# Retention rotary embedding: paired half-head tile layout with elementwise rotation in place of a rotation matmul, and split-contraction score matmuls

A Trainium2 kernel in raw Bass, reviewed for correctness before it was run.

## The reference

~~~python
import jax
import jax.numpy as jnp
from jax import lax
import numpy as np
D_MODEL = 1024
BATCH = 1
SEQ = 256
DEPTH = 2
HGRN_HEADS = 4
HGRN_DIM = 128
HGRN_WIDTH = HGRN_HEADS * HGRN_DIM
RET_HEADS = 4
RET_DIM = 128
RET_WIDTH = RET_HEADS * RET_DIM
SWA_Q_HEADS = 8
SWA_KV_HEADS = 2
SWA_DIM = 64
SWA_Q_WIDTH = SWA_Q_HEADS * SWA_DIM
SWA_KV_WIDTH = SWA_KV_HEADS * SWA_DIM
WINDOW = 128
SWA_BLOCK = 128
N_BRANCHES = 3
CHUNK = 64
ROPE_THETA = 10000.0
N_MEM = 256
X_HEADS = 4
X_DIM = D_MODEL // X_HEADS
PEER_HEADS = 8
PEER_N_KEYS = 128
PEER_N_EXPERTS = PEER_N_KEYS * PEER_N_KEYS
PEER_TOPK = 16
PEER_QDIM = 256
PEER_HALF = PEER_QDIM // 2
PEER_TOK_BLOCK = 128
EPS = 1e-6
NEG_BIG = -1e30
TINY = 1e-30
IN_SIZES = (HGRN_WIDTH,) * 4 + (RET_WIDTH,) * 4 + (SWA_Q_WIDTH, SWA_KV_WIDTH, SWA_KV_WIDTH, N_BRANCHES * D_MODEL)
IN_COLS = int(sum(IN_SIZES))
IN_SPLITS = tuple(int(c) for c in np.cumsum(IN_SIZES)[:-1])
kernel_name = 'hybrid_hgrn2_retnet_swa_peer'
def rmsnorm(x, g):
    xf = x.astype(jnp.float32)
    y = xf * lax.rsqrt(jnp.mean(xf * xf, axis=-1, keepdims=True) + EPS)
    if g is not None:
        y = y * g.astype(jnp.float32)
    return y.astype(x.dtype)
def rope(a, pos, inv_freq):
    ang = pos.astype(jnp.float32)[:, :, None, None] * inv_freq
    cos, sin = jnp.cos(ang), jnp.sin(ang)
    a1, a2 = jnp.split(a.astype(jnp.float32), 2, axis=-1)
    return jnp.concatenate([a1 * cos - a2 * sin, a2 * cos + a1 * sin], axis=-1).astype(a.dtype)
def split_heads(a, n):
    return a.reshape(a.shape[0], a.shape[1], n, -1)
def bhtd(a):
    return jnp.swapaxes(a, 1, 2)
def to_chunks(a):
    b, h, t, d = a.shape
    return jnp.moveaxis(a.reshape(b, h, t // CHUNK, CHUNK, d), 2, 0)
def from_chunks(a):
    n, b, h, c, d = a.shape
    return jnp.moveaxis(a, 0, 2).reshape(b, h, n * c, d)
def hgrn2_chunkwise(q, k, v, log_f):
    f32 = jnp.float32
    b, h, t, dk = q.shape
    dv = v.shape[-1]
    causal = jnp.tril(jnp.ones((CHUNK, CHUNK), dtype=bool))[:, :, None]
    def step(state, inp):
        qc, kc, vc, gc = inp
        cum = jnp.cumsum(gc, axis=2)
        o_inter = jnp.einsum('bhtk,bhkv->bhtv', qc * jnp.exp(cum), state)
        rel = jnp.where(causal, cum[:, :, :, None, :] - cum[:, :, None, :, :], NEG_BIG)
        scores = jnp.einsum('bhtk,bhsk,bhtsk->bhts', qc, kc, jnp.exp(rel))
        o = o_inter + jnp.einsum('bhts,bhsv->bhtv', scores, vc)
        last = cum[:, :, -1:, :]
        state = jnp.exp(last[:, :, 0, :, None]) * state + jnp.einsum('bhsk,bhsv->bhkv', kc * jnp.exp(last - cum), vc)
        return state, o
    s0 = jnp.zeros((b, h, dk, dv), f32)
    xs = tuple(to_chunks(a.astype(f32)) for a in (q, k, v, log_f))
    _, o = lax.scan(step, s0, xs)
    return from_chunks(o).astype(q.dtype)
def retention_chunkwise(q, k, v, log_gamma):
    f32 = jnp.float32
    b, h, t, dk = q.shape
    dv = v.shape[-1]
    idx = jnp.arange(CHUNK, dtype=f32)
    rel = idx[:, None] - idx[None, :]
    decay = jnp.exp(jnp.where(rel >= 0, log_gamma[:, None, None] * rel, NEG_BIG))
    q_decay = jnp.exp(log_gamma[:, None] * (idx + 1.0))[:, :, None]
    k_decay = jnp.exp(log_gamma[:, None] * (CHUNK - 1.0 - idx))[:, :, None]
    c_decay = jnp.exp(log_gamma * CHUNK)[:, None, None]
    def step(state, inp):
        qc, kc, vc = inp
        o_inter = jnp.einsum('bhtk,bhkv->bhtv', qc, state) * q_decay
        scores = jnp.einsum('bhtk,bhsk->bhts', qc, kc) * decay
        o = o_inter + jnp.einsum('bhts,bhsv->bhtv', scores, vc)
        state = c_decay * state + jnp.einsum('bhsk,bhsv->bhkv', kc * k_decay, vc)
        return state, o
    s0 = jnp.zeros((b, h, dk, dv), f32)
    xs = tuple(to_chunks(a.astype(f32)) for a in (q, k, v))
    _, o = lax.scan(step, s0, xs)
    return from_chunks(o).astype(q.dtype)
def swa_sink_attention(q, k, v, sinks):
    f32 = jnp.float32
    b, hq, t, dh = q.shape
    hkv = k.shape[1]
    g = hq // hkv
    nb = t // SWA_BLOCK
    qb = q.reshape(b, hkv, g, nb, SWA_BLOCK, dh)
    def band(a):
        ab = a.reshape(b, hkv, nb, SWA_BLOCK, dh)
        prev = jnp.pad(ab, ((0, 0), (0, 0), (1, 0), (0, 0), (0, 0)))[:, :, :-1]
        return jnp.concatenate([prev, ab], axis=3)
    kw, vw = band(k), band(v)
    s = jnp.einsum('bhgnqd,bhnkd->bhgnqk', qb, kw).astype(f32) * (dh ** -0.5)
    qi = jnp.arange(SWA_BLOCK)[:, None] + SWA_BLOCK
    ki = jnp.arange(2 * SWA_BLOCK)[None, :]
    rel = qi - ki
    in_window = (rel >= 0) & (rel < WINDOW)
    has_prev = (jnp.arange(nb) > 0)[:, None, None] | (ki >= SWA_BLOCK)[None]
    s = jnp.where(in_window[None] & has_prev, s, NEG_BIG)
    sink = sinks.astype(f32).reshape(1, hkv, g, 1, 1, 1)
    m = jnp.maximum(jnp.max(s, axis=-1, keepdims=True), sink)
    p = jnp.exp(s - m)
    denom = jnp.sum(p, axis=-1, keepdims=True) + jnp.exp(sink - m)
    o = jnp.einsum('bhgnqk,bhnkd->bhgnqd', p / denom, vw.astype(f32))
    return o.reshape(b, hq, t, dh).astype(q.dtype)
def memory_cross_attention(h, m, wq, wk, wv, wo):
    b, t, d = h.shape
    nm = m.shape[1]
    q = (h @ wq).reshape(b, t, X_HEADS, X_DIM)
    k = (m @ wk).reshape(b, nm, X_HEADS, X_DIM)
    v = (m @ wv).reshape(b, nm, X_HEADS, X_DIM)
    s = jnp.einsum('bthd,bmhd->bhtm', q, k).astype(jnp.float32) * (X_DIM ** -0.5)
    p = jax.nn.softmax(s, axis=-1)
    o = jnp.einsum('bhtm,bmhd->bthd', p, v.astype(jnp.float32)).reshape(b, t, d).astype(h.dtype)
    return o @ wo
def peer_ffn(h, wq, sub_keys, u_tab, v_tab):
    f32 = jnp.float32
    b, t, d = h.shape
    q = (h @ wq).reshape(b, t, PEER_HEADS, 2, PEER_HALF)
    s = jnp.einsum('bthpd,phnd->bthpn', q, sub_keys).astype(f32)
    sv, si = lax.top_k(s, PEER_TOPK)
    cand = (sv[..., 0, :, None] + sv[..., 1, None, :]).reshape(b, t, PEER_HEADS, PEER_TOPK * PEER_TOPK)
    cv, ci = lax.top_k(cand, PEER_TOPK)
    e1 = jnp.take_along_axis(si[..., 0, :], ci // PEER_TOPK, axis=-1)
    e2 = jnp.take_along_axis(si[..., 1, :], ci % PEER_TOPK, axis=-1)
    n_blk = (b * t) // PEER_TOK_BLOCK
    n_sel = PEER_HEADS * PEER_TOPK
    idx = (e1 * PEER_N_KEYS + e2).reshape(n_blk, PEER_TOK_BLOCK, n_sel)
    gate = jax.nn.softmax(cv, axis=-1).reshape(n_blk, PEER_TOK_BLOCK, n_sel)
    hb = h.reshape(n_blk, PEER_TOK_BLOCK, d)
    def block(args):
        hh, ii, gg = args
        act = jax.nn.gelu(jnp.einsum('td,ted->te', hh, u_tab[ii]).astype(f32), approximate=False)
        return jnp.einsum('te,ted->td', gg * act, v_tab[ii].astype(f32)).astype(hh.dtype)
    return lax.map(block, (hb, idx, gate)).reshape(b, t, d)
def setup_inputs(seed: int = 0) -> dict:
    key = jax.random.key(seed)
    ks = jax.random.split(key, 24)
    f32 = jnp.float32
    nrm = lambda k, shape, scale: jax.random.normal(k, shape, f32) * scale
    gain = lambda k, shape: 1.0 + 0.02 * jax.random.normal(k, shape, f32)
    offset = jax.random.randint(ks[2], (BATCH, 1), 0, 4096, dtype=jnp.int32)
    positions = offset + jnp.arange(SEQ, dtype=jnp.int32)[None, :]
    return {
        'x': nrm(ks[0], (BATCH, SEQ, D_MODEL), 1.0),
        'mem': nrm(ks[1], (BATCH, N_MEM, D_MODEL), 1.0),
        'positions': positions,
        'ln_mix': gain(ks[3], (DEPTH, D_MODEL)),
        'w_in': nrm(ks[4], (DEPTH, D_MODEL, IN_COLS), D_MODEL ** -0.5),
        'lb_param': nrm(ks[5], (DEPTH, HGRN_WIDTH), 1.0),
        'hgrn_norm': gain(ks[6], (DEPTH, HGRN_WIDTH)),
        'swa_sinks': nrm(ks[7], (DEPTH, SWA_Q_HEADS), 0.5),
        'w_br_hgrn': nrm(ks[8], (DEPTH, HGRN_WIDTH, D_MODEL), HGRN_WIDTH ** -0.5),
        'w_br_ret': nrm(ks[9], (DEPTH, RET_WIDTH, D_MODEL), RET_WIDTH ** -0.5),
        'w_br_swa': nrm(ks[10], (DEPTH, SWA_Q_WIDTH, D_MODEL), SWA_Q_WIDTH ** -0.5),
        'w_out': nrm(ks[11], (DEPTH, D_MODEL, D_MODEL), D_MODEL ** -0.5),
        'ln_xq': gain(ks[12], (DEPTH, D_MODEL)),
        'ln_xkv': gain(ks[13], (DEPTH, D_MODEL)),
        'w_xq': nrm(ks[14], (DEPTH, D_MODEL, D_MODEL), D_MODEL ** -0.5),
        'w_xk': nrm(ks[15], (DEPTH, D_MODEL, D_MODEL), D_MODEL ** -0.5),
        'w_xv': nrm(ks[16], (DEPTH, D_MODEL, D_MODEL), D_MODEL ** -0.5),
        'w_xo': nrm(ks[17], (DEPTH, D_MODEL, D_MODEL), D_MODEL ** -0.5),
        'ln_ffn': gain(ks[18], (DEPTH, D_MODEL)),
        'peer_wq': nrm(ks[19], (DEPTH, D_MODEL, PEER_HEADS * PEER_QDIM), D_MODEL ** -0.5),
        'peer_keys': nrm(ks[20], (DEPTH, 2, PEER_HEADS, PEER_N_KEYS, PEER_HALF), PEER_HALF ** -0.5),
        'peer_u': nrm(ks[21], (DEPTH, PEER_N_EXPERTS, D_MODEL), D_MODEL ** -0.5),
        'peer_v': nrm(ks[22], (DEPTH, PEER_N_EXPERTS, D_MODEL), PEER_HEADS ** -0.5),
        'ln_final': gain(ks[23], (D_MODEL,)),
    }
def reference(x, mem, positions, ln_mix, w_in, lb_param, hgrn_norm, swa_sinks, w_br_hgrn, w_br_ret, w_br_swa, w_out, ln_xq, ln_xkv, w_xq, w_xk, w_xv, w_xo, ln_ffn, peer_wq, peer_keys, peer_u, peer_v, ln_final):
    f32 = jnp.float32
    b, t, d = x.shape
    swa_inv_freq = ROPE_THETA ** (-jnp.arange(0, SWA_DIM, 2, dtype=f32) / SWA_DIM)
    ret_inv_freq = ROPE_THETA ** (-jnp.linspace(0.0, 1.0, RET_DIM // 2, dtype=f32))
    log_gamma = jnp.log(1.0 - 2.0 ** (-5.0 - jnp.arange(RET_HEADS, dtype=f32)))
    lb_sm = jax.nn.softmax(lb_param.astype(f32), axis=0)
    lower = jnp.cumsum(lb_sm, axis=0) - lb_sm[0]
    for l in range(DEPTH):
        h = rmsnorm(x, ln_mix[l])
        (hq, hf, hi, hg, rq, rk, rv, rg, sq, sk, sv, gate_logits) = jnp.split(h @ w_in[l], IN_SPLITS, axis=-1)
        lb = lower[l]
        z = hf.astype(f32)
        f_gate = lb + (1.0 - lb) * jax.nn.sigmoid(z)
        log_f = jnp.log(jnp.maximum(f_gate, TINY))
        k_in = (1.0 - lb) * jax.nn.sigmoid(-z)
        qa = bhtd(split_heads(jax.nn.silu(hq), HGRN_HEADS)) * (HGRN_DIM ** -0.5)
        oa = hgrn2_chunkwise(qa, bhtd(split_heads(k_in, HGRN_HEADS)), bhtd(split_heads(hi, HGRN_HEADS)), bhtd(split_heads(log_f, HGRN_HEADS)))
        oa = rmsnorm(bhtd(oa).reshape(b, t, HGRN_WIDTH), hgrn_norm[l]) * jax.nn.silu(hg)
        y_a = oa @ w_br_hgrn[l]
        qb = bhtd(rope(split_heads(rq, RET_HEADS), positions, ret_inv_freq))
        kb = bhtd(rope(split_heads(rk, RET_HEADS), positions, ret_inv_freq)) * (RET_DIM ** -0.5)
        ob = retention_chunkwise(qb, kb, bhtd(split_heads(rv, RET_HEADS)), log_gamma)
        ob = rmsnorm(bhtd(ob), None).reshape(b, t, RET_WIDTH) * jax.nn.silu(rg)
        y_b = ob @ w_br_ret[l]
        qc = bhtd(rope(split_heads(sq, SWA_Q_HEADS), positions, swa_inv_freq))
        kc = bhtd(rope(split_heads(sk, SWA_KV_HEADS), positions, swa_inv_freq))
        oc = swa_sink_attention(qc, kc, bhtd(split_heads(sv, SWA_KV_HEADS)), swa_sinks[l])
        y_c = bhtd(oc).reshape(b, t, SWA_Q_WIDTH) @ w_br_swa[l]
        gates = jax.nn.sigmoid(gate_logits.reshape(b, t, N_BRANCHES, d))
        mixed = gates[:, :, 0] * y_a + gates[:, :, 1] * y_b + gates[:, :, 2] * y_c
        x = x + mixed @ w_out[l]
        x = x + memory_cross_attention(rmsnorm(x, ln_xq[l]), rmsnorm(mem, ln_xkv[l]), w_xq[l], w_xk[l], w_xv[l], w_xo[l])
        x = x + peer_ffn(rmsnorm(x, ln_ffn[l]), peer_wq[l], peer_keys[l], peer_u[l], peer_v[l])
    return rmsnorm(x, ln_final)
_drawn_inputs = setup_inputs
def setup_inputs(seed=0):
    import zlib
    import numpy as np
    out = dict(_drawn_inputs(seed))
    spreads = {}
    factors = {'swa_sinks': 4.165, 'ln_xq': 3.651, 'ln_xkv': 3.042, 'ln_final': 2.904}
    for name, (base, spread) in spreads.items():
        noise = np.random.default_rng([zlib.crc32(name.encode()), seed]).standard_normal(out[name].shape)
        drawn = base * np.exp(spread * noise) if base else spread * noise
        out[name] = jnp.asarray(drawn.astype(out[name].dtype))
    for name, factor in factors.items():
        out[name] = (out[name] * factor).astype(out[name].dtype)
    return out
~~~

## The kernel before

This version passed the check below.

Parts that the change does not touch are left out, as marked.

~~~python
from contextlib import ExitStack
import numpy as np
import concourse.bass as bass
from concourse import mybir
ALU = mybir.AluOpType
ACT = mybir.ActivationFunctionType
AX = mybir.AxisListType
F32 = mybir.dt.float32
F32R = mybir.dt.float32r
BF16 = mybir.dt.bfloat16
I32 = mybir.dt.int32
U32 = mybir.dt.uint32
P = 128
D = 1024
KC = D // P
T = 256
NT = T // P
DEPTH = 2
EPS = 1e-6
TINY = 1e-30
NEG_BIG = -1e30
HEADS = 4
SWA_DIM = 64
N_MEM = 256
XH = 4
PH = 8
TOPK = 16
NK = 128
SLOTS = 4
AHEAD = 96
BATCH = 4
CHUNK = 16
CHUNKS = T // CHUNK
BATCHES = T // BATCH
GB = 8
PURE = 8
HEAD = 4
CANDS = HEAD * TOPK + (TOPK - HEAD) * HEAD
MIXED = 2
ALONE = PURE * SLOTS + 2
WOVEN = 28
TURN = 2 * AHEAD - NK
G_RQ, G_RK, G_RV, G_RG, G_SQ, G_SKV, G_HF, G_HQ, G_HI, G_HG = range(10)
G_GATE = 10
G_BR0, G_LATE, G_BR1, G_BR2 = 15, 16, 17, 18
G_BR = (G_BR0, G_BR1, G_BR2)
G_OUT, G_XK, G_XQ, G_XV, G_XO = 19, 21, 23, 25, 27
G_WQ = 29
G_AHEAD = 33
G_MAIN = G_AHEAD + AHEAD // SLOTS
N_MAIN = (NK - AHEAD) // 2
G_TAIL = G_MAIN + N_MAIN
N_TAIL = AHEAD // SLOTS
GROUPS = G_TAIL + N_TAIL
T_RQ, T_RV, T_RG, T_SQ, T_SKV, T_HF, T_HQ, T_HI, T_HG, T_GATE = 0, 8, 10, 14, 18, 20, 24, 28, 30, 34
T_LATE = 58
T_BR = (54, 62, 66)
T_OUT, T_XK, T_XQ, T_XV, T_XO, T_WQ, TILES = 70, 78, 86, 94, 98, 106, 122
P_RV, P_HI, P_XV, PAIRS = 0, 1, 2, 4
SQUARES = KC + KC + KC // 2
GATES_OF = (0, KC, 2 * KC)
HALF, QUARTER = 64, 32
LEVELS = (0, 1, 2, 4, 8, 16, 32, 64, 128)
def lay_constants():
    f = np.float32
    lin = np.arange(64, dtype=f) * (f(1) / f(63))
    lin[-1] = 1
    ret = (10000.0 ** (-lin.astype(np.float64))).astype(f)
    swa = (10000.0 ** (-np.arange(0, SWA_DIM, 2) / SWA_DIM)).astype(f)
    freq = np.stack([np.tile(ret, 2), np.tile(swa, 4)], 1)
    def rotation(dim):
        r = np.zeros((P, P), f)
        for p in range(P):
            half = (p % dim) < dim // 2
            r[p + dim // 2 if half else p - dim // 2, p] = -1.0 if half else 1.0
        return r
    rot = np.stack([rotation(P), rotation(SWA_DIM)], 1)
    s = np.arange(P)[:, None]
    t = np.arange(P)[None, :]
    gamma = np.log(1.0 - 2.0 ** (-5.0 - np.arange(HEADS)))
    decay = np.zeros((P, HEADS, 3 * P))
    for h in range(HEADS):
        decay[:, h, 0:P] = np.where(t >= s, np.exp(gamma[h] * (t - s)), 0)
        decay[:, h, P:2 * P] = np.exp(gamma[h] * (t + P - s))
        decay[:, h, 2 * P:] = decay[:, h, 0:P]
    decay *= P ** -0.5
    level = np.zeros((P, 6, HALF // 2), np.int32)
    for i, m in enumerate(LEVELS[1:7]):
        n = max(2 * m, QUARTER)
        early = s % n
        late = np.arange(n)[np.arange(n) // m % 2 == 1][None, :]
        level[:, i, 0:n // 2] = (early // (2 * m) == late // (2 * m)) & ((early // m) % 2 == 0)
# ... lines 93 to 96 left out
    return {
        "c_freq": freq, "c_rot": rot, "c_decay": decay.astype(f), "c_level": level, "c_window": window,
        "c_ident": np.eye(P, dtype=f), "c_iota": np.broadcast_to(np.arange(P, dtype=f), (P, P)).copy(),
    }
def build(nc, a):
    ctx = ExitStack()
    with ctx:
        def sb(name, shape, dt=F32):
            return ctx.enter_context(nc.sbuf_tensor(name, shape, dt))
        sems = {}
        def sem(name):
            if name not in sems:
                sems[name] = ctx.enter_context(nc.semaphore(name))
# ... lines 110 to 115 left out
        with nc.sbuf_tensor("o_r", [P, 6144], F32R) as o_r:
# ... lines 117 to 140 left out
        with nc.sbuf_tensor("arena_r", [P, 27392], F32R) as arena_r:
# ... lines 142 to 153 left out
        rq = part(0, HEADS, T)
        rk = part(1024, HEADS, T)
        rtmp = part(2048, HEADS, T)
        st = part(3072, HEADS, 3 * P)
        rv = part(4608, NT, 512)
        rg = part(5632, HEADS, T)
        rgs = part(6656, HEADS, T)
        hf = part(7680, HEADS, T)
        hq = part(8704, HEADS, T)
        hi = part(9728, NT, 512)
        hg = part(10752, HEADS, T)
        wqk = part(11776, 5, T)
        wv = part(14336, NT, P)
        gates = part(14592, 24, T)
        sv_cols = part(20480, T)
        decay = part(20736, HEADS, 3 * P)
        st_own = part(3072, HEADS * NT, P)
        st_across = part(4096, HEADS, P)
        level_mask = part(22272, 6, HALF // 2, dt=I32)
        window = part(23168, 3 * P)
        cosb = part(23552, 2, T)
        sinb = part(24064, 2, T)
        ang = part(2304, T)
        red = part(2816, T)
        posi = part(2816, T, dt=I32)
        rot = part(24576, 2, P)
        rrms = rq
        wp = st
        wpt = part(0, 4, 3 * P)
        cum = part(4608, 4 * T)
        kin = part(5632, 4 * T)
        hgs = rgs
        qin = part(13056, 4 * T)
        left = part(0, 4 * T)
        right = part(1024, 4 * T)
        operands = ((left, right), (part(7680, 4 * T), part(8704, 4 * T)))
        span = part(2048, 4 * T)
        ends = part(11776, T)
        small_f = part(8704, 4 * T)
        hgo = part(2048, HEADS, T)
        square = part(14592, KC, T)
# ... lines 195 to 228 left out
        branch_r = [part(0, 3, HEADS, T, of=o_r), part(3072, 3, HEADS, T, of=o_r)]
        mn_r = [part(0, KC, N_MEM, of=o_r), part(2048, KC, N_MEM, of=o_r)]
        xo_r = mn_r
        wide_r = part(0, 2, KC, T, of=o_r)
        u_r = [part(0, KC, T, of=o_r), part(2048, KC, T, of=o_r)]
        v_r = [part(6144, KC, T, of=arena_r), part(8192, KC, T, of=arena_r)]
        hr = [h_r[:, 0], h_r[:, 1]]
        gated_r = [part(0, 2, T, of=o_r), part(512, 2, T, of=o_r)]
        bank = ctx.enter_context(nc.psum_tensor("banks", [P, 8, 512], F32))
        four = bank[:, 0:4, :]
        rinv_p = bank[:, 7, 0:T]
        fold = bank[:, 7, 0:T]
        turn = bank[:, 7, T:2 * T]
        posf = bank[:, 6, 0:T]
        red_p = bank[:, 6, T:2 * T]
        best_p = bank[:, 2, 0:2 * P].rearrange("p (h s k) -> p h s k", h=PH, s=2)
        idx_p = bank[:, 2, 2 * P:4 * P].rearrange("p (h s k) -> p h s k", h=PH, s=2)
        place_p = bank[:, 3, 0:3 * P].rearrange("p (n k) -> p n k", n=3)
        iota_p = bank[:, 3, 3 * P:3 * P + TOPK]
        top_p = bank[:, 3, 3 * P + TOPK:3 * P + 2 * TOPK]
        def pair_of(b):
            return bank[:, b, :].rearrange("p (c t) -> p c t", c=2)
        mixed_2 = part(1024, 2, T)
        mixed = [mixed_2 if s == 2 else bank[:, s, :].rearrange("p (c t) -> p c t", c=2) for s in range(SLOTS)]
        mixed_end = [bank[:, 7 if s == 2 else s, :].rearrange("p (c t) -> p c t", c=2) for s in range(SLOTS)]
        def pview(b, banks, pattern, **k):
            return bank[:, b:b + banks, :].rearrange("p b n -> p (b n)").rearrange(pattern, **k)
        def tile_out(n):
            return bank[:, 4 + n % 2, 0:T]
        cum_p = pview(0, 2, "p n -> p n")
        span_p = pview(6, 2, "p n -> p n")
        def late_scores(i):
            n = max(2 * LEVELS[i], QUARTER)
            return bank[:, 2 + i % 2, 0:4 * n].rearrange("p (j b m) -> p j b m", j=HEADS * NT, m=LEVELS[i])
        def level_rows(i):
            n = max(2 * LEVELS[i], QUARTER)
            return [slice(p0, p0 + n) for p0 in range(0, P, n)]
        def row_sum(t):
            return bank[:, 2 * t:2 * t + 2, :].rearrange("p b n -> p (b n)")
# ... lines 268 to 271 left out
        def batches_of(q):
            n = BATCHES // MIXED
            return range(min(n, q * n // (WOVEN - 1)), min(n, (q + 1) * n // (WOVEN - 1)))
        def bc(ap, axis, n):
            s = list(ap.shape)
            s.insert(axis, n)
# ... lines 278 to 284 left out
        def _(sp):
# ... lines 286 to 294 left out
            for dst, src in ((freq[:, :], a["c_freq"]), (ident[:, :], a["c_ident"]), (iota_f[:, :], a["c_iota"])):
                sp.dma_start(dst, src).then_inc(sem("consts"), 16)
            load(0, 2)
            load(0, 3)
# ... lines 299 to 350 left out
        N_CONST = 3 * 16
# ... lines 352 to 362 left out
        def _(pe):
# ... lines 364 to 367 left out
            for s in range(SLOTS):
                pe.sem_inc(sem(f"slot{s}_used"), 1)
            def rms_sums(src, chunks, ready, at, out):
                pe.wait_ge(ready, at)
                for k in range(chunks):
# ... lines 373 to 386 left out
            def folded_sum(n):
                pe.wait_ge(sem("tiles_folded"), n + 1)
                pe.matmul(bank[:, 6, 0:T], ones[:, :], square[:, 0, :], start=True, stop=True).then_inc(sem("summed"), 1)
            for l in range(DEPTH):
                def ev(name, n=1, per=1):
# ... lines 392 to 396 left out
                def bank_free(n):
                    pe.wait_ge(sem("bank_free"), l * TILES + n + 1)
                def all_free(n):
                    pe.wait_ge(sem("bank_free"), l * TILES + n + 2)
                def product3(out, lhs, rhs, first, last):
# ... lines 402 to 404 left out
                def weights(s, k):
                    return [w[:, s, k * P:(k + 1) * P] for w in (w_hi, w_lo)]
                def feature_tile(g, s, n, src, norm=None, pairs=None, parts=None):
                    wait_tile(g, s)
                    bank_free(n)
# ... lines 410 to 417 left out
                    m.then_inc(sem(f"slot{s}_used"), 1)
                def wide_tile(g, s, n, src, pairs=None):
                    wait_tile(g, s)
                    bank_free(n)
# ... lines 422 to 427 left out
                    m.then_inc(sem(f"slot{s}_used"), 1)
                def token_group(g, n, src):
                    for s in range(SLOTS):
                        wait_tile(g, s)
                        for t in range(NT):
                            if s == 0:
                                bank_free(n + t)
                            for c in range(2):
                                k = 2 * s + c
                                m = product3(bank[:, 4 + t, :], [v[:, k, t * P:(t + 1) * P] for v in src],
                                             [w[:, s, c * 512:(c + 1) * 512] for w in (w_hi, w_lo)], k == 0, k == KC - 1)
                            if t:
                                m.then_inc(sem(f"slot{s}_used"), 1)
                            elif s == SLOTS - 1:
                                m.then_inc(sem("token_half"), 1)
                def group(g, n, tile, src):
                    for s in range(SLOTS):
                        tile(g, s, n + s, src)
                def groups(g0, count, n0, tile, src):
                    settle()
                    with pe.Fori(0, count) as i:
                        group(g0 + i, n0 + i * SLOTS, tile, src)
                settle()
                for t in range(2 * SLOTS):
                    feature_tile(G_RQ + t // SLOTS, t % SLOTS, T_RQ + t, u_r, parts=None if t else "u_ready")
                    if t == 0:
                        folded_pairs(l) if l else rms_pairs(0, 0)
                        pe.wait_ge(sem("consts"), N_CONST)
                ev("p_ready", SLOTS, 3 * SLOTS)
                ev("rope_tables", 32, 32)
                for n, src in enumerate((rq, rk)):
                    for j in range(2):
                        all_free(T_RQ + (HEADS if n == 0 else HEADS + 2 * j + 2))
                        m = pe.matmul(bank[:, 2 * n + j, :], rot[:, 0, :], src[:, 2 * j:2 * j + 2, :],
                                      start=True, stop=True)
                    m.then_inc(sem("ret_rotated"), 1)
                token_group(G_RV, T_RV, hr)
                group(G_RG, T_RG, feature_tile, hr)
                ev("ret_roped")
                for hd in range(HEADS):
                    pe.matmul(bank[:, hd, 0:2 * P], rk[:, hd, 0:P], rq[:, hd, :], start=True, stop=True)
                    m = pe.matmul(bank[:, hd, 2 * P:3 * P], rk[:, hd, P:T], rq[:, hd, P:T], start=True, stop=True)
                m.then_inc(sem("ret_scored"), 1)
                group(G_SQ, T_SQ, feature_tile, hr)
                for s in range(2):
                    feature_tile(G_SKV, s, T_SKV + s, hr)
                for s in range(2, SLOTS):
                    wait_tile(G_SKV, s)
                    pe.sem_inc(sem(f"slot{s}_used"), 1)
                def retained(hd):
                    return [st[:, hd, n * P:(n + 1) * P] for n in range(3)]
                def recurrent(hd):
                    return st_own[:, NT * hd, :], st_across[:, hd, :], st_own[:, NT * hd + 1, :]
                def weighted(values, scores, out0):
                    for hd in range(HEADS):
                        o = pview(out0, 2, "p (h t) -> p h t", h=HEADS)[:, hd, :]
                        v = values[:, :, hd * P:(hd + 1) * P]
                        first, across, second = scores(hd)
                        pe.matmul(o[:, 0:P], v[:, 0, :], first, start=True, stop=True)
                        pe.matmul(o[:, P:T], v[:, 0, :], across, start=True, stop=False)
                        m = pe.matmul(o[:, P:T], v[:, 1, :], second, start=False, stop=True)
                    return m
                ev("ret_decayed")
                weighted(rv, retained, 6).then_inc(sem("ret_summed"), 1)
                all_free(T_HF)
                for j in range(2):
                    pe.matmul(bank[:, j, :], rot[:, 1, :], wqk[:, 2 * j:2 * j + 2, :], start=True, stop=True)
                pe.matmul(bank[:, 2, 0:T], rot[:, 1, :], wqk[:, 4, :], start=True, stop=True
                          ).then_inc(sem("win_rotated"), 1)
                for t in range(NT):
                    m = pe.transpose(bank[:, 3, t * P:(t + 1) * P], sv_cols[:, t * P:(t + 1) * P], ident[:, :])
                m.then_inc(sem("sv_turned"), 1)
                group(G_HF, T_HF, feature_tile, hr)
                ev("win_roped")
                ev("ret_squared")
                for j in range(2):
                    m = pe.matmul(bank[:, j, :], ones[:, :], rtmp[:, 2 * j:2 * j + 2, :], start=True, stop=True)
                m.then_inc(sem("ret_normsum"), 1)
                group(G_HQ, T_HQ, feature_tile, hr)
                def window_scores(r):
                    for j in range(2):
                        for t, cols in enumerate((slice(0, P), slice(P, 3 * P))):
                            for half in range(2):
                                p0 = half * SWA_DIM
                                q = wqk[p0:p0 + SWA_DIM, 2 * r + j, t * P:(t + 1) * P]
                                k = wqk[p0:p0 + SWA_DIM, 4, 0:(t + 1) * P]
                                m = pe.matmul(bank[:, 2 * j + half, cols], q, k, start=True, stop=True)
                    m.then_inc(sem("win_scored"), 1)
                def window_turn(half):
# ... lines 517 to 768 left out
        def _(act):
# ... lines 770 to 802 left out
            for l in range(DEPTH):
# ... lines 804 to 807 left out
                def split_next(g, s):
                    used(act, l * GROUPS + g, s)
                    high_part(l * GROUPS + g + 1, s)
                def parts(src, dst, made, at, per, done):
                    ev(made, at, per)
                    act.activation(dst, src, ACT.Copy).then_inc(sem(done), 1)
                def pair_high(n, b):
                    parts(pair_of(b), hr[0][:, 2 * b:2 * b + 2, :], "p_made", n * SLOTS + b + 1, 3 * SLOTS, "p_high")
                for dst, src in ((posi, a["pos"].partition_broadcast(P).rearrange("p a t -> p (a t)")), (rot, a["c_rot"])):
                    act.dma_start(dst, src).then_inc(sem("rope_tables"), 16)
                split_next(-1, 3)
                take_root(l * 3, 0)
                for t in range(2 * SLOTS):
# ... lines 821 to 823 left out
                    if t == SLOTS:
                        for dst, src in ((decay, a["c_decay"]), (level_mask, a["c_level"]), (window, a["c_window"])):
                            act.dma_start(dst, src).then_inc(sem("tables"), 16)
                        act.dma_start(mem, a["mem"]).then_inc(sem("mem_loaded"), 16)
                def evac(g, s, dst):
# ... lines 829 to 844 left out
                        split_next(g, s)
                def by_feature(dst):
                    return lambda n: dst[:, bass.ds(n, 1), :]
                def token_half(t, g, n, dst):
                    if t == 0:
                        ev("token_half", n + 1, PAIRS)
                    else:
                        used(act, l * GROUPS + g, SLOTS - 1)
                    act.activation(dst(t), bank[:, 4 + t, :], ACT.Copy).then_inc(sem("bank_free"), 1)
                    if t:
                        high_part(l * GROUPS + g + 1, SLOTS - 1)
                def token_halves(g, n, dst):
                    for t in range(NT):
                        token_half(t, g, n, dst)
                ev("angles", 2, 4)
                act.activation(sinb[:, 0, :], sinb[:, 0, :], ACT.Sin).then_inc(sem("trig"), 1)
                act.activation(cosb[:, 0, :], cosb[:, 0, :], ACT.Sin).then_inc(sem("trig"), 1)
                for s in range(SLOTS - 1):
                    split_next(G_RV, s)
                token_halves(G_RV, P_RV, lambda t: rv[:, t, :])
                evac_group(G_RG, by_feature(rg))
                ev("angles", 4, 4)
                act.activation(sinb[:, 1, :], sinb[:, 1, :], ACT.Sin).then_inc(sem("trig"), 1)
                act.activation(cosb[:, 1, :], cosb[:, 1, :], ACT.Sin).then_inc(sem("trig"), 1)
                copied(T_SQ)
                act.activation(rgs, rg, ACT.Sigmoid).then_inc(sem("ret_sig"), 1)
                evac_group(G_SQ, by_feature(wqk))
                evac(G_SKV, 0, sv_cols.rearrange("p (a t) -> p a t", a=1))
                evac(G_SKV, 1, wqk[:, 4:5, :])
                split_next(G_SKV, 2)
                split_next(G_SKV, 3)
                ev("ret_summed")
                ro = pview(6, 2, "p (h t) -> p h t", h=HEADS)
                act.activation(rtmp, ro, ACT.Square).then_inc(sem("ret_squared"), 1)
                ev("sv_turned")
                act.activation(wv, bank[:, 3, 0:2 * P].rearrange("p (t n) -> p t n", t=NT), ACT.Copy).then_inc(sem("sv_out"), 1)
                evac_group(G_HF, by_feature(hf))
                ev("ret_normsum")
                act.activation(rrms, pview(0, 2, "p (h t) -> p h t", h=HEADS), ACT.Sqrt, bias=eps[:, :],
                               scale=1.0 / P).then_inc(sem("ret_rooted"), 1)
                evac_group(G_HQ, by_feature(hq))
                def window_exp(half, heads=range(4)):
                    ev("win_max", half + 1, 2)
# ... lines 888 to 1170 left out
        def _(dve):
            chained = [0]
            def link(ins):
                chained[0] += 1
                ins.then_inc(sem("setup_chain"), 1)
                dve.wait_ge(sem("setup_chain"), chained[0])
            dve.memset(eps[:, :], EPS)
# ... lines 1178 to 1199 left out
            def low_whole(g, s):
                dve.wait_ge(sem(f"high{s}"), g + 1)
                dve.tensor_tensor(w_lo[:, s, :], ring[:, s, :], w_hi[:, s, :], ALU.subtract).then_inc(sem(f"low{s}"), 1)
            def unscaled_low(k, gain, at):
                dve.wait_ge(sem("u_high"), at + k + 1)
                dve.scalar_tensor_tensor(u_r[1][:, k, :], x[:, k, :], gain[:, k:k + 1], u_r[0][:, k, :],
                                         ALU.mult, ALU.subtract).then_inc(sem("u_ready"), 1)
            low_whole(0, 0)
            dve.wait_ge(sem("small_loaded"), 16)
# ... lines 1209 to 1213 left out
            def fold_pair(l, b):
# ... lines 1215 to 1217 left out
                o = square[:, 0:2, :]
                dve.tensor_tensor(o, o, square[:, 2 * b:2 * b + 2, :], ALU.add).then_inc(sem("folded"), 1)
            low_whole(0, 2)
            dve.wait_ge(sem("consts"), N_CONST)
# ... lines 1222 to 1227 left out
            for l in range(DEPTH):
                def link(ins):
                    chained[0] += 1
                    ins.then_inc(sem("chain"), 1)
                    dve.wait_ge(sem("chain"), chained[0])
                def ev(name, n=1, per=1):
# ... lines 1234 to 1236 left out
                def out_of_banks(n):
                    dve.wait_ge(sem("bank_free"), l * TILES + n + 2)
                def low_of(dst, src, hi, high, at, per, done):
                    ev(high, at, per)
                    dve.tensor_tensor(dst, src, hi, ALU.subtract).then_inc(sem(done), 1)
                link(dve.tensor_copy(low[:, :], lower_all[:, bass.ds(l, 1), :].rearrange("p a n -> p (a n)")))
                link(dve.tensor_scalar(oml[:, :], low[:, :], -1.0, 1.0, ALU.mult, ALU.add))
# ... lines 1244 to 1265 left out
                def scaled_pair(b, gain):
                    for c in range(2):
                        k = 2 * b + c
                        ins = dve.scalar_tensor_tensor(pair_of(b)[:, c, :], x[:, k, :], gain[:, k:k + 1], rinv_p,
                                                       ALU.mult, ALU.mult)
                    ins.then_inc(sem("p_made"), 1)
                def pair_low(n, b):
                    low_of(hr[1][:, 2 * b:2 * b + 2, :], pair_of(b), hr[0][:, 2 * b:2 * b + 2, :], "p_high",
# ... lines 1274 to 1287 left out
                first_evac(4)
                pair_low(0, 2)
                ev("rope_tables", 32, 32)
                link(dve.tensor_copy(posf, posi))
                link(dve.tensor_scalar(ang, posf, freq[:, 0:1], None, ALU.mult))
                first_evac(5)
                pair_low(0, 3)
                angle(0, sinb, 0.0)
                first_evac(6)
                first_evac(7)
                angle(0, cosb, 0.25)
                def rope(dst, rotated, n, tiles):
                    link(dve.tensor_tensor(rotated, rotated, bc(sinb[:, n, :], 1, tiles), ALU.mult))
                    link(dve.tensor_tensor(dst, dst, bc(cosb[:, n, :], 1, tiles), ALU.mult))
                    return dve.tensor_tensor(dst, dst, rotated, ALU.add)
                out_of_banks(T_RV)
                ev("trig", 2, 4)
                ev("ret_rotated", 1, 2)
                link(rope(rq, pview(0, 2, "p (h t) -> p h t", h=HEADS), 0, HEADS))
                ev("ret_rotated", 2, 2)
                rope(rk, pview(2, 2, "p (h t) -> p h t", h=HEADS), 0, HEADS).then_inc(sem("ret_roped"), 1)
                link(dve.tensor_scalar(ang, posf, freq[:, 1:2], None, ALU.mult))
                angle(1, sinb, 0.0)
                angle(1, cosb, 0.25)
                ev("ret_sig")
                link(dve.tensor_tensor(rgs, rgs, rg, ALU.mult))
                ev("ret_scored")
                out_of_banks(T_SQ)
                ev("tables", 48, 48)
                dve.tensor_tensor(st, bank[:, 0:4, 0:3 * P], decay, ALU.mult).then_inc(sem("ret_decayed"), 1)
                out_of_banks(T_HF)
                ev("win_rotated")
                ev("trig", 4, 4)
                rope(wqk, pview(0, 3, "p (h t) -> p h t", h=6)[:, 0:5, :], 1, 5).then_inc(sem("win_roped"), 1)
                ev("ret_rooted")
                link(dve.reciprocal(rrms, rrms))
                link(dve.tensor_tensor(rrms, rrms, pview(6, 2, "p (h t) -> p h t", h=HEADS), ALU.mult))
                dve.tensor_tensor(rrms, rrms, rgs, ALU.mult).then_inc(sem("ret_out"), 1)
                def retained_low():
# ... lines 1327 to 1363 left out
                def log_sums():
                    ev("log_forget")
                    link(dve.scalar_tensor_tensor(cum, small_f, float(-60 * np.log(2.0) / 2.0 ** 60), cum,
                                                  ALU.mult, ALU.add))
                def halves(v, m):
                    return v.rearrange("p (b s m) -> p b s m", s=2, m=m)
                def span_of(m):
# ... lines 1371 to 1374 left out
                    dve.tensor_tensor(halves(span if m == 1 else span_p, m)[:, :, 0, :], bc(end, 2, m),
                                      c[:, :, 0, :], ALU.subtract).then_inc(sem("span_ready"), 1)
                def sums_of(m):
                    c = halves(cum if m == 1 else cum_p, m)
# ... lines 1379 to 1436 left out
                def gate_branch(b, tiles=range(SLOTS)):
                    g0 = GATES_OF[b]
                    ev("gates_ready", b + 1, 3)
                    for s in tiles:
# ... lines 1441 to 1446 left out
                        else:
                            dve.tensor_tensor(g, y, g, ALU.mult).then_inc(sem("bank_free"), 1)
                            out_of_banks(T_BR[b] + s + 1)
                            if b == 2:
                                dve.wait_ge(sem("mixed_ready"), l * 2 * SLOTS + s + 1)
                            dve.tensor_tensor(mixed_end[s], mixed_end[s] if b == 2 else o, g, ALU.add).then_inc(sem("mixed_ready"), 1)
                            if b == 2 and s:
                                low_mixed(s - 1)
# ... lines 1455 to 1468 left out
                link(dve.reciprocal(rinv[:, :], rinv[:, :]))
                dve.tensor_tensor(hgo, summed, bc(rinv[:, :], 1, HEADS), ALU.mult).then_inc(sem("hgrn_out"), 1)
                gate_branch(1, (0,))
                low_of(branch_r[1][:, 2, :, :], hgo, branch_r[0][:, 2, :, :], "branch_high", 4, 4, "branch_low")
# ... lines 1473 to 1483 left out
                def add_wide(g, k):
                    used(dve, l * GROUPS + g + k // SLOTS, k % SLOTS)
                    o = x[:, k, :]
                    link(dve.tensor_tensor(o, o, wide_out(k)[:, 1], ALU.add))
                    dve.tensor_tensor(o, o, tile_out(k), ALU.add).then_inc(sem("bank_free"), 1)
                for k in range(KC):
                    if k < SLOTS:
# ... lines 1491 to 1496 left out
                def add_low(n, dst):
                    ev("low_out", n + 1, 2 * KC)
                    k = n % KC
                    dve.tensor_tensor(dst[:, k, :], tile_out(k), dst[:, k, :], ALU.add).then_inc(sem("bank_free"), 1)
                add_low(0, kT)
                add_low(1, kT)
# ... lines 1503 to 1523 left out
                link(dve.reciprocal(rsum[:, :], rsum[:, :]))
                dve.tensor_tensor(xp, xp, bc(rsum[:, :], 2, N_MEM), ALU.mult).then_inc(sem("x_probs"), 1)
                xs = four.rearrange("p b (c m) -> p (b c) m", c=2)
                for b in range(4):
# ... lines 1528 to 1530 left out
                def unscaled_query(k):
                    ev("v_high", k + 1, KC)
                    dve.scalar_tensor_tensor(v_r[1][:, k, :], x[:, k, :], gain["ffn"][:, k:k + 1], v_r[0][:, k, :],
                                             ALU.mult, ALU.subtract).then_inc(sem("v_ready"), 1)
                for k in range(KC):
                    add_wide(G_XO, k)
# ... lines 1537 to 1555 left out
                pair_low(2, 3)
                def top16(rows, read=None):
                    def every(op):
                        for row in rows:
# ... lines 1560 to 1580 left out
                for t in range(NT):
# ... lines 1582 to 1606 left out
                    for side in range(2):
# ... lines 1608 to 1611 left out
                        if t == NT - 1:
# ... lines 1613 to 1616 left out
                            dve.tensor_tensor(sel[:, side, 2, :].rearrange("p (h k) -> p h k", h=PH), cbest[:, side],
                                              bc(top_p[:, side * PH:(side + 1) * PH], 2, TOPK), ALU.mult).then_inc(sem("selected"), 1)
                def one_hots(i, j, parity):
                    dve.wait_ge(sem("spread"), l * BATCHES + i * (BATCHES // MIXED) + j + 1)
# ... lines 1621 to 1623 left out
                    for t in range(BATCH):
                        at = bass.ds(i * P + j * BATCH + t, 1)
                        ins = dve.scalar_tensor_tensor(one2[:, parity, t], bc(iota_f[:, :], 1, 2), col2[:, at],
                                                       bank[:, bass.ds(i, 1), :].rearrange(
                                                           "p a (u v t) -> p (a u) v t", u=2, v=2)[
                                                           :, :, 1, j * BATCH + t:j * BATCH + t + 1].to_broadcast([P, 2, P]), ALU.is_equal, ALU.mult)
                    ins.then_inc(sem("hot_ready"), 1)
                per_chunk = CHUNK // BATCH
                def spread_out(i, j, parity):
# ... lines 1633 to 1635 left out
                    chunk = stage[:, j // per_chunk % 2, :, at:at + BATCH]
                    dve.tensor_tensor(chunk, chunk, table[:, 1], ALU.add).then_inc(sem("spread_free"), 1)
                def low_part(g, s):
                    dve.wait_ge(sem(f"high{s}"), l * GROUPS + g + 1)
# ... lines 1640 to 1665 left out
                def gated_low(m, parity):
                    dve.wait_ge(sem("gated_high"), l * NK + m + 1)
                    dve.tensor_tensor(gated_r[1][:, parity, :], product, gated_r[0][:, parity, :],
                                      ALU.subtract).then_inc(sem("gated"), 1)
                settle()
                low_part(G_MAIN, 0)
# ... lines 1672 to 1676 left out
                def add_up(n, r):
                    dve.wait_ge(sem("up_low"), l * (NK - AHEAD) + n + 1)
                    dve.tensor_tensor(tile_out(r), tile_out(r), low_half[:, r, :], ALU.add).then_inc(sem("up_whole"), 1)
                def main(i, first, last):
                    for r in range(16):
# ... lines 1682 to 1745 left out
def kernel(x, mem, positions, ln_mix, w_in, lb_param, hgrn_norm, swa_sinks, w_br_hgrn, w_br_ret, w_br_swa, w_out,
           ln_xq, ln_xkv, w_xq, w_xk, w_xv, w_xo, ln_ffn, peer_wq, peer_keys, peer_u, peer_v, ln_final):
    import concourse.bacc as bacc
    from concourse.bass_utils import run_bass_kernel_spmd
    f = np.float32
    def by_chunk(v):
        v = np.asarray(v)
        return np.ascontiguousarray(v.reshape(v.shape[:-1] + (-1, P)).swapaxes(-1, -2))
    def tiles(w):
        rows, cols = w.shape
        return w.reshape(rows // P, P, cols // P, P).transpose(2, 1, 0, 3).reshape(cols // P, P, -1)
    def token_tiles(w):
        return w.reshape(SLOTS, 2, P, -1, 512).transpose(3, 0, 2, 1, 4).reshape(-1, P, D)
    stream = np.empty((DEPTH * GROUPS * SLOTS, P, D), f)
    keys = np.empty((DEPTH, P, 2 * PH, NK), f)
    pair = np.concatenate([np.r_[j * SWA_DIM:(j + 1) * SWA_DIM, (j + 4) * SWA_DIM:(j + 5) * SWA_DIM] for j in range(4)])
    for l in range(DEPTH):
        out = stream[l * GROUPS * SLOTS:(l + 1) * GROUPS * SLOTS]
        def put(g, t, s=0):
            out[g * SLOTS + s:g * SLOTS + s + len(t)] = t
        w = np.asarray(w_in[l])
        hq, hf, hi, hg, rq, rk, rv, rg, sq, sk, sv, gl = np.split(w, np.cumsum([512] * 9 + [P, P]), axis=1)
        gl = np.roll(gl, -D, axis=1)
        late = (GATES_OF[2] + SLOTS) * P
        for g, part in ((G_RQ, rq), (G_RK, rk), (G_RG, rg), (G_SQ, sq[:, pair]), (G_HF, hf), (G_HQ, hq),
                        (G_HG, hg), (G_GATE, gl[:, :late]), (G_LATE, gl[:, late:]), (G_XK, w_xk[l]), (G_OUT, w_out[l]),
                        (G_XQ, w_xq[l]), (G_XO, w_xo[l]), (G_WQ, peer_wq[l])):
            put(g, tiles(np.asarray(part)))
        for g, part in ((G_RV, rv), (G_HI, hi), (G_XV, w_xv[l])):
            put(g, token_tiles(np.asarray(part)))
        for s, part in enumerate((sv, sk, sk, sk)):
            put(G_SKV, tiles(part), s)
        for b, part in enumerate((w_br_ret[l], np.asarray(w_br_swa[l])[pair], w_br_hgrn[l])):
            t = tiles(np.asarray(part)).reshape(4, 2, P, 512).transpose(0, 2, 1, 3).reshape(4, P, D)
            put(G_BR[b], t)
        keys[l] = np.asarray(peer_keys[l]).transpose(3, 1, 0, 2).reshape(P, 2 * PH, NK)
        u = np.asarray(peer_u[l]).reshape(NK, NK, KC, P).transpose(1, 3, 2, 0).reshape(NK, P, D)
        v = np.asarray(peer_v[l]).reshape(NK, NK, D).transpose(1, 0, 2)
        put(G_AHEAD, np.roll(u[:AHEAD], TURN, axis=0))
        m = out[G_MAIN * SLOTS:G_TAIL * SLOTS].reshape(N_MAIN, SLOTS, P, D)
        m[:, 0::2] = u[AHEAD:].reshape(N_MAIN, 2, P, D)
        m[:, 1::2] = v[:NK - AHEAD].reshape(N_MAIN, 2, P, D)
        put(G_TAIL, v[NK - AHEAD:])
    small = np.concatenate(
        [by_chunk(v) for v in (ln_mix, ln_xq, ln_xkv, ln_ffn, hgrn_norm)]
        + [np.broadcast_to(np.asarray(swa_sinks)[:, None, [0, 4, 1, 5, 2, 6, 3, 7]], (DEPTH, P, 8))], axis=2)
# ... lines 1792 to 1803 left out
    aps = {n: nc.dram_tensor(f"in_{n}", v.shape, mybir.dt.from_np(v.dtype), kind="ExternalInput").ap()
           for n, v in arrays.items()}
    aps["gates"] = nc.dram_tensor("gates_dram", (CHUNKS, P, NK, CHUNK), F32, kind="Internal").ap()
    aps["out"] = nc.dram_tensor("out_dram", (NT, P, D), F32, kind="ExternalOutput").ap()
# ... lines 1808 to 1812 left out
~~~

## The change

The columns of the retention query and key weights are permuted on the host, so that tile 2j+s holds half s of heads 2j and 2j+1, on partitions 0–63 and 64–127. The partner of every rotary element then sits on the same partition of a neighbouring tile. VectorE can therefore rotate with plain multiplies and adds, and TensorE no longer runs the four rotation matmuls or makes the round trip behind `ret_rotated`. The sine and cosine go to PSUM bank 1, the cross products use banks 2 and 3, and each head's scores become two accumulated 64-row matmuls. The rotation constant shrinks to the single matrix that the window attention needs.

~~~diff
--- before.py
+++ after.py
@@ -59,8 +59,9 @@
 P_RV, P_HI, P_XV, PAIRS = 0, 1, 2, 4
 SQUARES = KC + KC + KC // 2
 GATES_OF = (0, KC, 2 * KC)
 HALF, QUARTER = 64, 32
+RET_HALF = P // 2
 LEVELS = (0, 1, 2, 4, 8, 16, 32, 64, 128)
 def lay_constants():
     f = np.float32
     lin = np.arange(64, dtype=f) * (f(1) / f(63))
@@ -73,9 +74,9 @@
         for p in range(P):
             half = (p % dim) < dim // 2
             r[p + dim // 2 if half else p - dim // 2, p] = -1.0 if half else 1.0
         return r
-    rot = np.stack([rotation(P), rotation(SWA_DIM)], 1)
+    rot = rotation(SWA_DIM)
     s = np.arange(P)[:, None]
     t = np.arange(P)[None, :]
     gamma = np.log(1.0 - 2.0 ** (-5.0 - np.arange(HEADS)))
     decay = np.zeros((P, HEADS, 3 * P))
@@ -175,9 +176,9 @@
         sinb = part(24064, 2, T)
         ang = part(2304, T)
         red = part(2816, T)
         posi = part(2816, T, dt=I32)
-        rot = part(24576, 2, P)
+        rot = part(24576, P)
         rrms = rq
         wp = st
         wpt = part(0, 4, 3 * P)
         cum = part(4608, 4 * T)
@@ -240,8 +241,10 @@
         fold = bank[:, 7, 0:T]
         turn = bank[:, 7, T:2 * T]
         posf = bank[:, 6, 0:T]
         red_p = bank[:, 6, T:2 * T]
+        ret_sin = bank[:, 1, 0:T]
+        ret_cos = bank[:, 1, T:2 * T]
         best_p = bank[:, 2, 0:2 * P].rearrange("p (h s k) -> p h s k", h=PH, s=2)
         idx_p = bank[:, 2, 2 * P:4 * P].rearrange("p (h s k) -> p h s k", h=PH, s=2)
         place_p = bank[:, 3, 0:3 * P].rearrange("p (n k) -> p n k", n=3)
         iota_p = bank[:, 3, 3 * P:3 * P + TOPK]
@@ -454,20 +457,19 @@
                         folded_pairs(l) if l else rms_pairs(0, 0)
                         pe.wait_ge(sem("consts"), N_CONST)
                 ev("p_ready", SLOTS, 3 * SLOTS)
                 ev("rope_tables", 32, 32)
-                for n, src in enumerate((rq, rk)):
-                    for j in range(2):
-                        all_free(T_RQ + (HEADS if n == 0 else HEADS + 2 * j + 2))
-                        m = pe.matmul(bank[:, 2 * n + j, :], rot[:, 0, :], src[:, 2 * j:2 * j + 2, :],
-                                      start=True, stop=True)
-                    m.then_inc(sem("ret_rotated"), 1)
                 token_group(G_RV, T_RV, hr)
                 group(G_RG, T_RG, feature_tile, hr)
                 ev("ret_roped")
-                for hd in range(HEADS):
-                    pe.matmul(bank[:, hd, 0:2 * P], rk[:, hd, 0:P], rq[:, hd, :], start=True, stop=True)
-                    m = pe.matmul(bank[:, hd, 2 * P:3 * P], rk[:, hd, P:T], rq[:, hd, P:T], start=True, stop=True)
+                for pair in range(HEADS // 2):
+                    for cols, keys_at, queries_at in ((slice(0, 2 * P), slice(0, P), slice(0, T)),
+                                                      (slice(2 * P, 3 * P), slice(P, T), slice(P, T))):
+                        for part_of in range(2):
+                            for side in range(2):
+                                rows = slice(side * RET_HALF, (side + 1) * RET_HALF)
+                                m = pe.matmul(bank[:, 2 * pair + side, cols], rk[rows, 2 * pair + part_of, keys_at],
+                                              rq[rows, 2 * pair + part_of, queries_at], start=(part_of == 0), stop=(part_of == 1))
                 m.then_inc(sem("ret_scored"), 1)
                 group(G_SQ, T_SQ, feature_tile, hr)
                 for s in range(2):
                     feature_tile(G_SKV, s, T_SKV + s, hr)
@@ -490,10 +492,10 @@
                 ev("ret_decayed")
                 weighted(rv, retained, 6).then_inc(sem("ret_summed"), 1)
                 all_free(T_HF)
                 for j in range(2):
-                    pe.matmul(bank[:, j, :], rot[:, 1, :], wqk[:, 2 * j:2 * j + 2, :], start=True, stop=True)
-                pe.matmul(bank[:, 2, 0:T], rot[:, 1, :], wqk[:, 4, :], start=True, stop=True
+                    pe.matmul(bank[:, j, :], rot[:, :], wqk[:, 2 * j:2 * j + 2, :], start=True, stop=True)
+                pe.matmul(bank[:, 2, 0:T], rot[:, :], wqk[:, 4, :], start=True, stop=True
                           ).then_inc(sem("win_rotated"), 1)
                 for t in range(NT):
                     m = pe.transpose(bank[:, 3, t * P:(t + 1) * P], sv_cols[:, t * P:(t + 1) * P], ident[:, :])
                 m.then_inc(sem("sv_turned"), 1)
@@ -856,10 +858,10 @@
                 def token_halves(g, n, dst):
                     for t in range(NT):
                         token_half(t, g, n, dst)
                 ev("angles", 2, 4)
-                act.activation(sinb[:, 0, :], sinb[:, 0, :], ACT.Sin).then_inc(sem("trig"), 1)
-                act.activation(cosb[:, 0, :], cosb[:, 0, :], ACT.Sin).then_inc(sem("trig"), 1)
+                act.activation(ret_sin, sinb[:, 0, :], ACT.Sin).then_inc(sem("trig"), 1)
+                act.activation(ret_cos, cosb[:, 0, :], ACT.Sin).then_inc(sem("trig"), 1)
                 for s in range(SLOTS - 1):
                     split_next(G_RV, s)
                 token_halves(G_RV, P_RV, lambda t: rv[:, t, :])
                 evac_group(G_RG, by_feature(rg))
@@ -1299,14 +1301,20 @@
                 def rope(dst, rotated, n, tiles):
                     link(dve.tensor_tensor(rotated, rotated, bc(sinb[:, n, :], 1, tiles), ALU.mult))
                     link(dve.tensor_tensor(dst, dst, bc(cosb[:, n, :], 1, tiles), ALU.mult))
                     return dve.tensor_tensor(dst, dst, rotated, ALU.add)
+                def rope_halves(v):
+                    halves_of = v.rearrange("p (j s) t -> p j s t", s=2)
+                    crossed = pview(2, 2, "p (s j t) -> p s j t", s=2, j=2)
+                    for s in range(2):
+                        ins = dve.tensor_tensor(crossed[:, s], halves_of[:, :, 1 - s, :], bc(ret_sin, 1, 2), ALU.mult)
+                    link(dve.tensor_tensor(v, v, bc(ret_cos, 1, HEADS), ALU.mult))
+                    dve.tensor_tensor(halves_of[:, :, 0, :], halves_of[:, :, 0, :], crossed[:, 0], ALU.subtract)
+                    return dve.tensor_tensor(halves_of[:, :, 1, :], halves_of[:, :, 1, :], crossed[:, 1], ALU.add)
                 out_of_banks(T_RV)
                 ev("trig", 2, 4)
-                ev("ret_rotated", 1, 2)
-                link(rope(rq, pview(0, 2, "p (h t) -> p h t", h=HEADS), 0, HEADS))
-                ev("ret_rotated", 2, 2)
-                rope(rk, pview(2, 2, "p (h t) -> p h t", h=HEADS), 0, HEADS).then_inc(sem("ret_roped"), 1)
+                link(rope_halves(rq))
+                rope_halves(rk).then_inc(sem("ret_roped"), 1)
                 link(dve.tensor_scalar(ang, posf, freq[:, 1:2], None, ALU.mult))
                 angle(1, sinb, 0.0)
                 angle(1, cosb, 0.25)
                 ev("ret_sig")
@@ -1758,17 +1766,19 @@
         return w.reshape(SLOTS, 2, P, -1, 512).transpose(3, 0, 2, 1, 4).reshape(-1, P, D)
     stream = np.empty((DEPTH * GROUPS * SLOTS, P, D), f)
     keys = np.empty((DEPTH, P, 2 * PH, NK), f)
     pair = np.concatenate([np.r_[j * SWA_DIM:(j + 1) * SWA_DIM, (j + 4) * SWA_DIM:(j + 5) * SWA_DIM] for j in range(4)])
+    halves = np.concatenate([np.r_[h * P + s * RET_HALF:h * P + (s + 1) * RET_HALF]
+                             for j in range(HEADS // 2) for s in range(2) for h in (2 * j, 2 * j + 1)])
     for l in range(DEPTH):
         out = stream[l * GROUPS * SLOTS:(l + 1) * GROUPS * SLOTS]
         def put(g, t, s=0):
             out[g * SLOTS + s:g * SLOTS + s + len(t)] = t
         w = np.asarray(w_in[l])
         hq, hf, hi, hg, rq, rk, rv, rg, sq, sk, sv, gl = np.split(w, np.cumsum([512] * 9 + [P, P]), axis=1)
         gl = np.roll(gl, -D, axis=1)
         late = (GATES_OF[2] + SLOTS) * P
-        for g, part in ((G_RQ, rq), (G_RK, rk), (G_RG, rg), (G_SQ, sq[:, pair]), (G_HF, hf), (G_HQ, hq),
+        for g, part in ((G_RQ, rq[:, halves]), (G_RK, rk[:, halves]), (G_RG, rg), (G_SQ, sq[:, pair]), (G_HF, hf), (G_HQ, hq),
                         (G_HG, hg), (G_GATE, gl[:, :late]), (G_LATE, gl[:, late:]), (G_XK, w_xk[l]), (G_OUT, w_out[l]),
                         (G_XQ, w_xq[l]), (G_XO, w_xo[l]), (G_WQ, peer_wq[l])):
             put(g, tiles(np.asarray(part)))
         for g, part in ((G_RV, rv), (G_HI, hi), (G_XV, w_xv[l])):
~~~

## The check

The check is the build for the chip, then a run in the instruction-level simulator with its race detector on. The run must end, and the outputs must be finite and agree with the reference within bounds. The ways it can end:

A. it passes
B. a data race: two accesses to the same memory (SBUF, PSUM or DRAM) that nothing orders, a PSUM bank conflict among them
C. a semaphore race: a wait that different increments can meet, or an increment or clear that is not ordered with a wait and can change what the wait sees
D. deadlock or hang: instructions wait on each other for ever, whether the build finds the cycle, the simulator stops, or the run times out
E. NaN or inf turns up in an output or on the way
F. wrong values: finite, but they differ from the reference by more than the check allows
G. a read of memory that was never written or still holds another tile's data, or an access out of bounds
H. the build refuses the kernel: no space, an operand or instruction that the hardware rules do not allow, or a check of the builder such as low-precision accumulation
I. the chip stops the program with an error

## The review, before the run

**Layout.** `halves` lists, for each j and s, the 64 columns of head 2j and then of head 2j+1. That is 2·2·2·64 = 512 columns, so tile 2j+s has head 2j on rows 0–63 and head 2j+1 on rows 64–127. `freq` column 0 is `np.tile(ret, 2)`, so partition p carries frequency p % 64, which is right for both heads. In the visible code only the rotation and the scores read `rq` and `rk` as head data. `rrms = rq` is later reuse of the memory.

**Rotation.** `crossed[:, 0]` is second half × sin and is subtracted from the first half. `crossed[:, 1]` is first half × sin and is added to the second. This matches the reference's signs. `pview(2, 2, "p (s j t) -> p s j t", s=2, j=2)` gives t = 256, with s = 0 in bank 2 and s = 1 in bank 3. Each VectorE instruction has one SBUF and one PSUM input, within the limit in the Trainium skill's PSUM page.

**Scores.** Output bank `2 * pair + side` is the head number. The two `part_of` terms sum that head's halves. In each bank, columns 0:256 get both matmuls before columns 256:384 issue a `start`, so the bank-wide clear of written bits hits no open group. A given bank is only ever written from one row half in this block, so the two row tiles never share a bank. `window_scores` already uses 64-row fp32 operands at partition 64 with full-height outputs.

**Bank 1.** VectorE wrote `pair_of(1)` here; ScalarE's `pair_high` and VectorE's `pair_low` read it. ScalarE writes `ret_sin` only after `ev("angles", 2, 4)`. VectorE reaches the second angle after `pair_low(0, 3)`, which itself waits on `p_high`. VectorE reads the result after `ev("trig", 2, 4)`. TensorE overwrites bank 1 after `ev("ret_roped")`, raised by the last instruction of the key rotation. Every edge is present.

**Banks 2 and 3.** Their pair users finish before the angles. Meanwhile TensorE and ScalarE work in banks 4 and 5 for `G_RV` and `G_RG`. The scores wait for `ret_roped`, after the last read of `crossed`.

**Counts.** `out_of_banks(T_RV)` waits for l·122 + 10: two initial credits plus eight evacuations, so every query and key tile is complete before VectorE rereads it. TensorE lost its `all_free` waits, but `token_group` still waits for 9 before bank 4 and 10 before bank 5. It cannot raise `token_half` before both, so ScalarE's increments cannot satisfy VectorE's wait early. Both the increments and the waits of `ret_rotated` are gone, and `trig` still gets four per layer.

**Deadlock.** The rotation no longer depends on a TensorE rotation result. ScalarE waits on VectorE's angles and VectorE on ScalarE's sines. TensorE reaches `ret_roped` after `G_RG`, whose evacuation ScalarE does after the first two sines. There is no cycle.

**Constants.** `c_rot`, the `rot` view, its DMA and both window matmuls are all [128, 128]. TensorE keeps `ev("rope_tables", 32, 32)`.

**Least trusted place.** In `rope_halves` the two cross products read `v`, and `link(dve.tensor_tensor(v, v, bc(ret_cos, 1, HEADS), ALU.mult))` overwrites it with no wait between. This is write-after-read on one in-order engine. The earlier instruction's reads precede the later one's writes, so no stale data results. The real read-after-write hazards, on `v` and `crossed`, are covered by that link's wait, since the third instruction completes after the first two. `scaled_pair` already signals two instructions through the last one. The subtract and the add touch disjoint tiles 0, 2 and 1, 3. The query rotation is linked before the key rotation reuses `crossed`.

**Numerics.** Everything stays fp32. Only the order of the 128-term score sums changes, at rounding level. A flipped expert choice from that is possible but unlikely.

A 0.90, B 0.04, C 0.01, D 0.01, E 0.005, F 0.02, G 0.005, H 0.01, I 0.00

Forecast: A

## The result

The version failed with a data race.

~~~text
RaceCondition: Single-core race (core 0)
WRITE(arena) without proper synchronization with prior op READ(arena) which is DVE instruction #73, but this WRITE is only synchronized with DVE instructions through #72.
Prior Instruction I-15226 : DVE TensorTensor wait:S[trig]>=2 out=[dt.float32@banks_set+1024:[[4096, 128], [1, 512]]] in=[dt.float32@arena_set+256:[[27392, 128], [512, 2], [1, 256]], dt.float32@banks_set+512:[[4096, 128], [0, 2], [1, 256]]] op=AluOpType.mult 
Current Instruction I-15228 : DVE TensorTensor out=[dt.float32@arena_set:[[27392, 128], [1, 1024]]] in=[dt.float32@arena_set:[[27392, 128], [1, 1024]], dt.float32@banks_set+768:[[4096, 128], [0, 4], [1, 256]]] op=AluOpType.mult  update:S[chain]++1
~~~

## The repair

A later version passed the same check. Against the failing version:

~~~diff
--- before.py
+++ after.py
@@ -1301,18 +1301,19 @@
                 def rope(dst, rotated, n, tiles):
                     link(dve.tensor_tensor(rotated, rotated, bc(sinb[:, n, :], 1, tiles), ALU.mult))
                     link(dve.tensor_tensor(dst, dst, bc(cosb[:, n, :], 1, tiles), ALU.mult))
                     return dve.tensor_tensor(dst, dst, rotated, ALU.add)
                 def rope_halves(v):
                     halves_of = v.rearrange("p (j s) t -> p j s t", s=2)
                     crossed = pview(2, 2, "p (s j t) -> p s j t", s=2, j=2)
                     for s in range(2):
                         ins = dve.tensor_tensor(crossed[:, s], halves_of[:, :, 1 - s, :], bc(ret_sin, 1, 2), ALU.mult)
+                    link(ins)
                     link(dve.tensor_tensor(v, v, bc(ret_cos, 1, HEADS), ALU.mult))
                     dve.tensor_tensor(halves_of[:, :, 0, :], halves_of[:, :, 0, :], crossed[:, 0], ALU.subtract)
                     return dve.tensor_tensor(halves_of[:, :, 1, :], halves_of[:, :, 1, :], crossed[:, 1], ALU.add)
                 out_of_banks(T_RV)
                 ev("trig", 2, 4)
                 link(rope_halves(rq))
                 rope_halves(rk).then_inc(sem("ret_roped"), 1)
                 link(dve.tensor_scalar(ang, posf, freq[:, 1:2], None, ALU.mult))
                 angle(1, sinb, 0.0)
~~~

## Why

The fault is in `rope_halves`. Its loop issues two cross products, `ins = dve.tensor_tensor(crossed[:, s], halves_of[:, :, 1 - s, :], bc(ret_sin, 1, 2), ALU.mult)`, and both read `v`. The next instruction, `link(dve.tensor_tensor(v, v, bc(ret_cos, 1, HEADS), ALU.mult))`, overwrites all of `v` in place. The helper `link` adds its increment to the instruction it wraps and waits afterwards, so this link orders what follows the cosine multiply. Nothing orders the cosine multiply after the two cross products. The variable `ins` is assigned and never used.

The addresses in the message identify the instructions. A bank holds 512 fp32 values, so `banks_set+1024` is the start of bank 2, which is `crossed[:, 0]`. `banks_set+512` is the start of bank 1, which is `ret_sin`, and `banks_set+768` is `ret_cos`. `rq` is `part(0, HEADS, T)`, so `arena_set+256` with step 512 and count 2 is tiles 1 and 3, the second halves. I-15226 is therefore the cross product for s = 0 in the call on `rq`. I-15228 is the cosine multiply over all 1024 elements per partition of `rq`.

I-15226 carries the wait `trig>=2` and is VectorE instruction #73. I-15228 shows no wait, and the detector credits it with VectorE completions through #72 only. The read of tiles 1 and 3 by #73 and the write over them are then unordered, which is a write-after-read race on SBUF.

The tool prints one pair. By the same lines, the s = 1 cross product reads tiles 0 and 2, which the cosine multiply also overwrites, with no wait between. The call on `rk` repeats the pattern. Neither of these was reported.

The old `rope` did not have this hazard. Its first multiply read `rotated` and `sinb` but not `dst`, and it was linked as well. Replacing the rotation matmul by cross products that read `v` itself created the dependency.

The repair adds one line, `link(ins)`, after the loop. It raises `chain` when the s = 1 cross product completes and makes VectorE wait for that count. Completion of the second cross product also covers the first, and the later version passed with only this increment. All reads of `v` are then finished before the cosine multiply starts. The wait values stay in step because `chained[0]` counts every call of `link`. This is a real ordering and not a way of hiding the access from the detector.

The repair touches nothing else. The column permutation, the split score matmuls, the use of banks 1 to 3, the removal of `ret_rotated` and the smaller `rot` are the same in the version that passed.

The failing run does not show whether its values were right, because the race ended it. The passing version has the same arithmetic and agreed with the reference.

## On a chip

Not run on a chip, and harm there is not shown. The Trainium skill's VectorE page measures stale data without a semaphore only for a same-engine read-after-write; here an instruction overwrites what earlier ones read, a case for which the page gives no measurement. Its account of the pipeline, in which the next instruction starts after the last input is consumed, suggests that only the checker objects, but the page also says that an instruction not held starts earlier, so this is no guarantee.

## The review in hindsight

The review found the exact place, described the missing wait and called it the least trusted. It then dismissed it: "This is write-after-read on one in-order engine. The earlier instruction's reads precede the later one's writes, so no stale data results." That passage answers whether data would go wrong, while the check asks whether anything orders the two accesses. No line of code and no page was cited for the claim that issue order is enough.

The same paragraph called the read-after-write hazards the "real" ones, and B received 0.04.

The code gave the warning before any run. `ins` is assigned in the loop and then dropped, whereas `scaled_pair` uses the same pattern and ends with `ins.then_inc(sem("p_made"), 1)`. In the code shown, `link` makes VectorE wait on its own instructions, a sign that the kernel does not take issue order alone as enough between dependent ones.

The other traces in the review, on the layout, the signs, the banks, `out_of_banks(T_RV)` and the absence of a cycle, agree with the version that passed after a one-line repair.

## What to carry to other kernels

When a step is rewritten so that it reads a buffer the next instruction updates in place, look for a wait between the last reader and the writer, even when both run on the same engine. The race detector in this run did not accept program order on VectorE as ordering a write after an earlier read. A self-wait placed after the overwriting instruction orders what follows it; it does not order the overwrite after the reads before it. In the version that passed the check, one wait on the last of the two VectorE reads was accepted for both.
